# A change to a kernel

A Trainium2 kernel in Tile for eight cores. Each change is traced through the code before it is run; then its result is given, and at the end why.

## The inputs

From the reference program:

~~~python
D_MODEL = 1024
BATCH = 1
SEQ = 1024
DEPTH = 1
CHUNK = 64
Q_BLOCK = 128
A_HEADS = 8
A_HEAD_DIM = 64
A_WIDTH = A_HEADS * A_HEAD_DIM
IDX_HEADS = 8
IDX_DIM = 64
TOPK_MAX = 256
REL_BUCKETS = 32
REL_MAX_DIST = 128
B_WIDTH = 512
CONV_K = 31
PLE_DIM = 256
EPS = 1e-6
IN_SIZES = (A_WIDTH, A_WIDTH, A_WIDTH, A_WIDTH,
            IDX_HEADS * IDX_DIM, IDX_DIM, IDX_HEADS,
            2 * B_WIDTH, B_WIDTH,
            D_MODEL, D_MODEL)
IN_WIDTH = 4 * A_WIDTH + IDX_HEADS * IDX_DIM + IDX_DIM + IDX_HEADS + 3 * B_WIDTH + 2 * D_MODEL
kernel_name = "hybrid_dsa_conformer_gated_block"
_first_inputs = setup_float32
_narrow_inputs = setup_float32
~~~

The reference program's inputs, by name, type and shape, before any split over the cores:

~~~text
x: bfloat16 [1, 1024, 1024]
p: bfloat16 [1, 1, 1024, 256]
norm_in_g: bfloat16 [1, 1024]
w_in: bfloat16 [1, 1024, 6216]
conv_w: bfloat16 [1, 31, 1, 512]
conv_b: bfloat16 [1, 512]
conv_ln_g: bfloat16 [1, 512]
conv_ln_b: bfloat16 [1, 512]
w_branch_a: bfloat16 [1, 512, 1024]
w_branch_b: bfloat16 [1, 512, 1024]
w_out: bfloat16 [1, 1024, 1024]
ple_norm_g: bfloat16 [1, 1024]
w_ple_gate: bfloat16 [1, 1024, 1024]
w_ple_proj: bfloat16 [1, 256, 1024]
rel_bias: bfloat16 [32, 8]
final_norm_g: bfloat16 [1024]
~~~

## The kernel

This version passes the check below.

~~~python
import numpy as np
import ml_dtypes
import concourse.bass as bass
from concourse import mybir
from concourse.replica_groups import get_cc_xor_peer_info
ALL = ("core_a", "core_b", "hbm")
BF = mybir.dt.bfloat16
FH = mybir.dt.float16
F32 = mybir.dt.float32
ACTF = mybir.ActivationFunctionType
ALU = mybir.AluOpType
AX = mybir.AxisListType
GROUPS = [list(range(8))]
BIG = 1.0e30
NT = 16
TOPK = 256.0
def input_shard_spec():
    return {"x": (None, ALL, None), "p": (None, None, ALL, None)}
def _bucket_onehot():
    import math
    rel = np.arange(384) - 255
    half, max_exact = 16, 8
    base = np.where(rel > 0, half, 0)
    n = np.abs(rel)
    nf = np.maximum(n, 1).astype(np.float32)
    large = max_exact + (
        np.log(nf / np.float32(max_exact)).astype(np.float32)
        / np.float32(math.log(128 / max_exact))
        * np.float32(half - max_exact)
    ).astype(np.int32)
    large = np.minimum(large, half - 1)
    b = base + np.where(n < max_exact, n, large)
    oh = np.zeros((32, 384), np.float32)
    oh[b, np.arange(384)] = 1.0
    oh[15] -= 1.0
    return oh.astype(ml_dtypes.bfloat16)
class _Ordered:
    def __init__(self, tc, engine):
        self._tc, self._engine = tc, engine
    def __getattr__(self, name):
        call = getattr(self._engine, name)
        def ordered(*args, **kwargs):
            ins = call(*args, **kwargs)
            if hasattr(ins, "ins"):
                self._tc.keep_in_program_order(ins)
            return ins
        return ordered
def kernel(tc, ins, outs):
    nc = tc.nc
    x, p, w_in = ins["x"], ins["p"], ins["w_in"]
    out = outs[0]
    V, S, G, T, Q = nc.vector, nc.scalar, nc.gpsimd, nc.tensor, nc.sync
    bf = lambda a: np.ascontiguousarray(a.astype(ml_dtypes.bfloat16))
    c_onehot = nc.inline_tensor(_bucket_onehot(), name="c_onehot")
    c_mask = nc.inline_tensor(
        bf(np.where(np.arange(1792) < 896, -BIG, 0.0)[None, :]), name="c_mask")
    pw2 = (1.0 + 2.0**-12) * (2.0 ** -np.arange(1, NT + 2))
    c_pow2 = nc.inline_tensor(np.tile(pw2.astype(np.float32), (128, 1)), name="c_pow2")
    with (
        tc.sbuf_pool(name="c", bufs=1) as C,
        tc.psum_pool(name="ps", bufs=4) as PS,
        tc.psum_pool(name="pb", bufs=2) as PB,
        tc.psum_pool(name="pa", bufs=1) as PA,
        tc.tile_pool(name="dr", bufs=1, space=bass.MemoryType.DRAM) as DR,
    ):
        def ps(shape, dt=F32):
            return PS.tile(shape, dt, name="psf", tag="psf")
        def pb_(shape, dt=F32):
            return PB.tile(shape, dt, name="psb", tag="psb")
        xo = C.tile([128, 1024], BF, name="xo")
        Q.dma_start(out=xo[:], in_=x[0, :, :])
        pid = nc.sync.partition_id()
        pidv = nc.vector.partition_id()
        pida = nc.scalar.partition_id()
        g8 = C.tile([8, 128], BF, name="g8")
        Q.dma_start(out=g8[:], in_=ins["norm_in_g"][0, :].rearrange("(k p) -> k p", p=128))
        w_kw = C.tile([128, 8, 72], BF, name="w_kw")
        kp = lambda ap: ap.rearrange("(k p) c -> p k c", p=128)
        Q.dma_start(out=w_kw[:], in_=kp(w_in[0, :, 2560:2632]))
        kT = C.tile([128, 8, 1024], FH, name="kT")
        w_qi = C.tile([128, 8, 512], BF, name="w_qi", tag="w_qi")
        Q.dma_start(out=w_qi[:], in_=kp(w_in[0, :, 2048:2560]))
        def shard(dst, c0, n):
            Q.dma_start(out=dst, in_=kp(w_in[0, :, bass.ds(pid * n + c0, n)]))
        w_q = C.tile([128, 8, 512], BF, name="w_q", tag="w_q")
        Q.dma_start(out=w_q[:, :, 0:256], in_=kp(w_in[0, :, 0:256]))
        cw = C.tile([33, 128], BF, name="cw")
        G.memset(cw[:], 0.0)
        for b in range(2):
            Q.dma_start(out=cw[1 - b : 32 - b, b * 64 : b * 64 + 64], in_=ins["conv_w"][0, :, 0, bass.ds(pid * 64, 64)])
            Q.dma_start(out=cw[32:33, b * 64 : b * 64 + 64], in_=ins["conv_b"][0:1, bass.ds(pid * 64, 64)])
        maskb = C.tile([128, 1024], BF, name="maskb")
        Q.dma_start(out=maskb[:, 0:896], in_=c_mask[0:1, bass.ds(pid * 128, 896)].to_broadcast([128, 896]))
        pow2 = C.tile([128, NT + 1], F32, name="pow2")
        S.dma_start(out=pow2[:], in_=c_pow2[:, :])
        onehot = C.tile([32, 384], BF, name="onehot")
        S.dma_start(out=onehot[:], in_=c_onehot[:, :])
        rb = C.tile([32, 8], BF, name="rb")
        S.dma_start(out=rb[:], in_=ins["rel_bias"][:, :])
        dum = C.tile([128, 512], FH, name="dum")
        G.memset(dum[:], 0.0)
        mhalf = C.tile([128, 1], F32, name="mhalf")
        V.memset(mhalf[:], -0.5)
        neg = C.tile([128, 1], F32, name="neg")
        V.memset(neg[:], -1.0)
        ones = C.tile([128, 128], BF, name="ones")
        V.memset(ones[:], 1.0)
        ident = C.tile([128, 128], BF, name="ident")
        G.affine_select(ident[:], ones[:], pattern=[[-1, 128]], compare_op=ALU.is_equal, fill=0.0,
                        base=0, channel_multiplier=1)
        identh = C.tile([128, 128], FH, name="identh")
        V.tensor_copy(identh[:], ident[:])
        flip = C.tile([128, 128], BF, name="flip")
        G.affine_select(flip[:], ones[:], pattern=[[1, 128]], compare_op=ALU.is_equal, fill=0.0,
                        base=-127, channel_multiplier=1)
        V.memset(maskb[:, 896:1024], 0.0)
        V.memset(maskb[0:64, 960:1024], -BIG)
        acc = [PA.tile([128, 512], F32, name=f"acc{n}", tag=f"acc{n}") for n in range(2)]
        for _ in range(8):
            T.matmul(acc[0][:], dum[:, 0:128], dum[:], start=True, stop=True)
        kix2 = C.tile([64, 16, 128], FH, name="kix2")
        hTall = C.tile([128, 8, 8, 128], FH, name="hTall")
        vv = C.tile([128, 8, 8, 66], FH, name="vv")
        crecv = C.tile([128, 8, 64], FH, name="crecv")
        grb = C.tile([128, 8, 256], FH, name="grb")
        gra = C.tile([128, 8, 128], FH, name="gra")
        cc_cm = tc.collective(
            replica_groups=GROUPS,
            shared_outs=[kix2[:], hTall[:], kT[0:64], vv[:], crecv[:], grb[:], gra[:]], sems=7)
        cc = cc_cm.__enter__()
        junk = C.tile([128, 1024], BF, name="junk")
        junka = C.tile([128, 1024], BF, name="junka")
        ss2 = C.tile([128, 2], F32, name="ss2")
        S.activation(junka[:, 0:512], xo[:, 0:512], ACTF.Square, accum_out=ss2[:, 0:1])
        V.tensor_tensor_reduce(junk[:, 512:1024], xo[:, 512:1024], xo[:, 512:1024], 1.0, 0.0,
                               ALU.mult, ALU.add, ss2[:, 1:2])
        ms = C.tile([128, 1], F32, name="ms")
        V.tensor_tensor(ms[:], ss2[:, 0:1], ss2[:, 1:2], ALU.add)
        V.tensor_scalar(ms[:], ms[:], 1.0 / 1024, 1e-6, ALU.mult, ALU.add)
        r_o = C.tile([128, 1], F32, name="r_o")
        G.tensor_tensor(r_o[:], ms[:], mhalf[:], ALU.pow)
        gT = C.tile([128, 8], F32, name="gT")
        pg = ps([128, 8], BF)
        T.transpose(pg[:], g8[:], ident[0:8, 0:8])
        S.copy(gT[:], pg[:])
        hn = C.tile([128, 1024], FH, name="hn")
        hT = C.tile([128, 8, 128], FH, name="hT")
        for half in range(2):
            sl = slice(half * 512, half * 512 + 512)
            V.tensor_scalar(hn[:, sl], xo[:, sl], r_o[:], None, ALU.mult)
            pt = [ps([128, 2, 128], FH) for _ in range(2)]
            for k in range(4):
                kk = half * 4 + k
                T.transpose(pt[k // 2][:, k % 2, :], hn[:, kk * 128 : kk * 128 + 128], identh[:])
            for k in range(2):
                S.mul(hT[:, half * 4 + k, :], pt[0][:, k, :], gT[:, half * 4 + k : half * 4 + k + 1])
            c = slice(half * 4 + 2, half * 4 + 4)
            V.tensor_tensor(hT[:, c, :], pt[1][:], gT[:, c].unsqueeze(2).to_broadcast([128, 2, 128]), ALU.mult)
        for _ in range(2):
            T.matmul(acc[0][:], hT[:, 0, :], dum[:], start=True, stop=True)
        pk = ps([64, 128])
        for k in range(8):
            T.matmul(pk[:], w_kw[:, k, 0:64], hT[:, k, :], start=(k == 0), stop=(k == 7))
        kix_my = C.tile([64, 128], FH, name="kix_my")
        V.tensor_copy(kix_my[:], pk[:])
        for d in range(2):
            with tc.high_priority():
                cc.remote_dma_broadcast_einops(kix2[:, d * 8 : d * 8 + 8, :], kix_my[:], remote_sem=cc.sems[0],
                                               repeat="R p f -> S p R f")
        cc.wait_inc(cc.sems[0], 32, acquire=[kix2[:]])
        with tc.high_priority():
            cc.remote_dma_broadcast_einops(hTall[:], hT[:], remote_sem=cc.sems[1], repeat="R p k f -> S p R k f")
        cc.wait_inc(cc.sems[1], 16, acquire=[hTall[:]])
        pw = ps([128, 8])
        for k in range(8):
            T.matmul(pw[:], hT[:, k, :], w_kw[:, k, 64:72], start=(k == 0), stop=(k == 7))
        wabs = C.tile([128, 8], F32, name="wabs")
        S.activation(wabs[:], pw[:], ACTF.Abs)
        wsg = C.tile([128, 8], F32, name="wsg")
        V.tensor_scalar(wsg[:], pw[:], 0.0, 2.0, ALU.is_ge, ALU.mult)
        V.tensor_scalar(wsg[:], wsg[:], -1.0, None, ALU.add)
        wmx = C.tile([128, 1], F32, name="wmx")
        V.tensor_reduce(wmx[:], wabs[:], AX.X, ALU.max)
        V.tensor_scalar(wmx[:], wmx[:], 1e-30, 64.0, ALU.max, ALU.mult)
        V.reciprocal(wmx[:], wmx[:])
        V.tensor_scalar(wabs[:], wabs[:], wmx[:], None, ALU.mult)
        dsg = C.tile([128, 8, 128], FH, name="dsg")
        for h in range(8):
            V.tensor_scalar(dsg[:, h, :], identh[:], wsg[:, h : h + 1], None, ALU.mult)
        qix = C.tile([128, 4, 128], FH, name="qix")
        for _ in range(2):
            T.matmul(acc[0][:], hT[:, 7, :], dum[:], start=True, stop=True)
        pq = ps([128, 4, 128])
        for m in range(4):
            for k in range(8):
                T.matmul(pq[:, m, :], w_qi[:, k, m * 128 : m * 128 + 128], hT[:, k, :],
                         start=(k == 0), stop=(k == 7))
        S.copy(qix[:], pq[:])
        qT = [C.tile([128, 2, 128], FH, name=f"qT{g}") for g in range(2)]
        def queries(g):
            pq2 = ps([128, 2, 128])
            for m in range(2):
                for k in range(8):
                    c0 = (2 * g + m) * 128
                    T.matmul(pq2[:, m, :], w_q[:, k, c0 : c0 + 128], hT[:, k, :], start=(k == 0), stop=(k == 7))
            return pq2
        def keep_q(g, pq2):
            S.mul(qT[g][:], pq2[:], 0.125)
        pq0 = queries(0)
        for _ in range(4):
            T.matmul(acc[0][:], w_q[:, 7, 128:256], dum[:], start=True, stop=True)
        cwT = C.tile([128, 34], F32, name="cwT")
        pcw = ps([128, 34], BF)
        T.transpose(pcw[:, 0:33], cw[:], ident[0:33, 0:33])
        kixr = C.tile([128, 8, 128], FH, name="kixr")
        S = _Ordered(tc, S)
        for n in range(2):
            for b in range(2):
                copy, at = (V.tensor_copy, pidv) if n == 0 else (S.copy, pida)
                copy(kixr[b * 64 : b * 64 + 64, n * 4 : n * 4 + 4], kix2[:, bass.ds(at + 1 + 4 * n, 4), :])
        keep_q(0, pq0)
        S.copy(cwT[:, 0:33], pcw[:, 0:33])
        def gate(dst, after):
            G.tensor_copy(dst, after)
        def wload(src, kt, c0, n, name, after, tag=None):
            t = C.tile([128, kt, n], BF, name=name, tag=tag or name)
            if after is not None:
                gate(t[0:1, 0, 0:1], after)
            Q.dma_start(out=t[:], in_=kp(src[0, :, c0 : c0 + n]))
            return t
        g1 = kix2[0:1, 15, 0:1]
        w_gl = C.tile([128, 8, 128], BF, name="w_gl")
        gate(w_gl[0:1, 0, 0:1], g1)
        shard(w_gl[:, :, 0:64], 2632, 64)
        shard(w_gl[:, :, 64:128], 2632 + 512, 64)
        w_kv = C.tile([128, 8, 128], BF, name="w_kv", tag="w_kv")
        gate(w_kv[0:1, 0, 0:1], g1)
        shard(w_kv[:, :, 0:64], 512, 64)
        shard(w_kv[:, :, 64:128], 1024, 64)
        gate(w_q[0:1, 0, 256:257], g1)
        Q.dma_start(out=w_q[:, :, 256:512], in_=kp(w_in[0, :, 256:512]))
        w_gb = C.tile([128, 8, 256], BF, name="w_gb")
        gate(w_gb[0:1, 0, 0:1], g1)
        shard(w_gb[:, :, 0:128], 5192, 128)
        shard(w_gb[:, :, 128:192], 1536, 64)
        shard(w_gb[:, :, 192:256], 3656, 64)
        w_ga = C.tile([128, 8, 128], BF, name="w_ga")
        gate(w_ga[0:1, 0, 0:1], g1)
        shard(w_ga[:], 4168, 128)
        po = C.tile([128, 256], BF, name="po")
        gate(po[0:1, 0:1], g1)
        Q.dma_start(out=po[:], in_=p[0, 0, :, :])
        gp8 = C.tile([8, 128], BF, name="gp8")
        gate(gp8[0:1, 0:1], g1)
        Q.dma_start(out=gp8[:], in_=ins["ple_norm_g"][0, :].rearrange("(k p) -> k p", p=128))
        w_pp = wload(ins["w_ple_proj"], 2, 0, 1024, "w_pp", g1)
        def bload(name, n, after, tag=None):
            t = C.tile([128, n], BF, name="b_" + name, tag=tag or "b_" + name)
            if after is not None:
                gate(t[0:1, 0:1], after)
            src = ins[name]
            src = src[0:1, :] if len(src.shape) == 2 else src[None, :]
            Q.dma_start(out=t[:], in_=src.to_broadcast([128, n]))
            return t
        ln_g = bload("conv_ln_g", 512, g1)
        ln_b = bload("conv_ln_b", 512, g1)
        cwh = C.tile([128, 32], BF, name="cwh")
        gate(cwh[0:1, 0:1], g1)
        G.tensor_scalar(cwh[:], cwT[:, 0:32], 0.5, None, ALU.mult)
        dg = C.tile([128, 32, 64], BF, name="dg")
        for b in range(2):
            G.affine_select(dg[b * 64 : b * 64 + 64], cwh[b * 64 : b * 64 + 64].unsqueeze(2).to_broadcast([64, 32, 64]),
                            pattern=[[0, 32], [-1, 64]], compare_op=ALU.is_equal, fill=0.0, base=0,
                            channel_multiplier=1)
        T, V, G = (_Ordered(tc, engine) for engine in (T, V, G))
        rl = C.tile([128, 8, 1024], FH, name="rl", tag="big16")
        s = C.tile([128, 1024], F32, name="s")
        hi = C.tile([128, 2], F32, name="hi")
        nlo = C.tile([128, 2], F32, name="nlo")
        pend = []
        def score_sum(n, h):
            sl = slice(n * 512, n * 512 + 512)
            T.matmul(acc[n][:], dsg[:, h, :], rl[:, h, sl], start=(h == 0), stop=(h == 7))
        def top(n):
            sl = slice(n * 512, n * 512 + 512)
            V.tensor_tensor_reduce(s[:, sl], acc[n][:], maskb[:, sl], 1.0, -3e38, ALU.add, ALU.max, hi[:, n : n + 1])
        def bottom(n):
            sl = slice(n * 512, n * 512 + 512)
            V.tensor_tensor_reduce(junk[:, sl], maskb[:, sl], acc[n][:], 1.0, -3e38, ALU.subtract, ALU.max,
                                   nlo[:, n : n + 1])
        for grp in range(4):
            n = grp // 2
            if grp == 3:
                top(0)
            sl = slice(n * 512, n * 512 + 512)
            for hp in range(grp % 2 * 2, grp % 2 * 2 + 2):
                pds = [(pb_ if (n * 4 + hp) % 3 == 2 else ps)([128, 512]) for _ in range(2)]
                for b in range(2):
                    T.matmul(pds[b][:], qix[b * 64 : b * 64 + 64, hp, :], kixr[b * 64 : b * 64 + 64, n * 4 : n * 4 + 4, :],
                             start=True, stop=True)
                S.activation(rl[:, 2 * hp, sl], pds[0][:], ACTF.Relu, scale=wabs[:, 2 * hp : 2 * hp + 1])
                if (n, hp) == (1, 1):
                    S.activation(rl[:, 2 * hp + 1, sl], pds[1][:], ACTF.Relu, scale=wabs[:, 2 * hp + 1 : 2 * hp + 2])
                else:
                    V.tensor_scalar(rl[:, 2 * hp + 1, sl], pds[1][:], 0.0, wabs[:, 2 * hp + 1 : 2 * hp + 2],
                                    ALU.max, ALU.mult)
                pend.append((n, 2 * hp))
                pend.append((n, 2 * hp + 1))
            while len(pend) > 4:
                score_sum(*pend.pop(0))
        while pend:
            score_sum(*pend.pop(0))
        top(1)
        bottom(1)
        with tc.high_priority():
            nlo1 = nlo[:, 1:2]
            rng = C.tile([128, 1], F32, name="rng")
            V.scalar_tensor_tensor(rng[:], hi[:, 0:1], hi[:, 1:2], nlo1, ALU.max, ALU.add)
            nslk = C.tile([128, 1], F32, name="nslk")
            V.scalar_tensor_tensor(nslk[:], rng[:], -(2.0**-13), nlo1, ALU.mult, ALU.subtract)
            wid = C.tile([128, NT + 1], F32, name="wid")
            V.tensor_scalar(wid[:], pow2[:], rng[:], None, ALU.mult)
            one = lambda name: C.tile([128, 1], F32, name=name, bufs=3)
            e = wid[:, 0:1]
            ub = nslk
            for i in range(NT):
                last = i == NT - 1
                c1, e2, ub2 = one("c1"), one("e"), one("ub")
                V.scalar_tensor_tensor(junk[:], s[:], e, ub[:].to_broadcast([128, 1024]), ALU.subtract, ALU.is_ge,
                                       accum_out=c1[:])
                V.scalar_tensor_tensor(ub2[:], e, ub[:], wid[:, i : i + 1] if last else wid[:, i + 1 : i + 2],
                                       ALU.add, ALU.subtract)
                V.tensor_scalar(e2[:], c1[:], TOPK - 0.5, wid[:, i : i + 1], ALU.is_ge, ALU.mult)
                e, ub = e2[:], ub2
            t1 = one("t1")
            V.tensor_tensor(t1[:], e, ub[:], ALU.add)
            M = C.tile([128, 1024], BF, name="M")
            V.tensor_scalar(M[:], s[:], t1[:], BIG, ALU.is_lt, ALU.mult)
        rs = C.tile([128, 1], F32, name="rs")
        G.tensor_scalar(rs[:], r_o[:], 1.0, None, ALU.min)
        rsh = C.tile([128, 1], F32, name="rsh")
        G.tensor_scalar(rsh[:], rs[:], 0.5, None, ALU.mult)
        ep4 = C.tile([128, 1], F32, name="ep4")
        G.tensor_tensor(ep4[:], rs[:], rs[:], ALU.mult)
        ep1 = C.tile([128, 1], F32, name="ep1")
        G.tensor_scalar(ep1[:], ep4[:], 1e-6, None, ALU.mult)
        G.tensor_scalar(ep4[:], ep4[:], 4e-6, None, ALU.mult)
        cT = C.tile([128, 512, 2], FH, name="cT")
        G.memset(cT[:], 0.0)
        fold = C.tile([128, 64], FH, name="fold")
        for b in range(2):
            G.tensor_copy(fold[b * 64 : b * 64 + 64], identh[b * 64 : b * 64 + 64, b * 64 : b * 64 + 64])
        kmy = C.tile([64, 16, 128], FH, name="kmy")
        vT = C.tile([64, 8, 128], FH, name="vT")
        vmy = C.tile([128, 16, 66], FH, name="vmy")
        G.memset(vmy[:, :, 64:66], 2.0)
        u2 = C.tile([128, 528], BF, name="u2")
        G.memset(u2[:, 0:15], 0.0)
        for n in range(2):
            pu = pb_([128, 512])
            for k in range(8):
                T.matmul(pu[:], w_gl[:, k, :], hTall[:, n * 4 : n * 4 + 4, k, :], start=(k == 0), stop=(k == 7))
            th = C.tile([64, 256, 2], FH, name="th", bufs=2)
            S.activation(th[:], pu[64:128].rearrange("p (a b) -> p a b", b=2), ACTF.Tanh, scale=0.5)
            lin = C.tile([64, 256, 2], FH, name="lin", bufs=2)
            S.copy(lin[:], pu[0:64].rearrange("p (a b) -> p a b", b=2))
            G.tensor_tensor(th[:], th[:], lin[:], ALU.mult)
            for b in range(2):
                G.tensor_tensor(u2[b * 64 : b * 64 + 64, 15 + n * 256 : 271 + n * 256], th[:, :, b], lin[:, :, b], ALU.add)
        tab = C.tile([8, 384], BF, name="tab")
        pbt = ps([8, 384])
        T.matmul(pbt[:], rb[:], onehot[:], start=True, stop=True)
        S.copy(tab[:], pbt[:])
        tabd = DR.tile([8, 384], BF, name="tabd")
        Q.dma_start(out=tabd[:], in_=tab[:])
        Hk = C.tile([128, 8, 256], BF, name="Hk")
        win = tabd[:, 0:256]
        Q.dma_start(out=Hk[:], in_=bass.AP(win.tensor, win.offset, [[1, 128], [384, 8], [1, 256]]))
        for n in range(2):
            pp = ps([128, 4, 128])
            for k in range(8):
                T.matmul(pp[:], w_kv[:, k, :], hTall[:, n * 4 : n * 4 + 4, k, :], start=(k == 0), stop=(k == 7))
            S.copy(kmy[:, n * 4 : n * 4 + 4, :], pp[0:64])
            G.tensor_copy(kmy[:, 8 + n * 4 : 12 + n * 4, :], kmy[:, n * 4 : n * 4 + 4, :])
            S.copy(vT[:, n * 4 : n * 4 + 4, :], pp[64:128])
        def windows(t, n, step):
            ap = t[:, 1:9, 0:step]
            return bass.AP(ap.tensor, ap.offset, [list(ap.ap[0]), [step, 8], [1, n]])
        with tc.high_priority():
            cc.remote_dma_broadcast_einops(kT[0:64], windows(kmy, 1024, 128), remote_sem=cc.sems[2],
                                           rearrange="R p S f -> S p R f")
        cc.wait_inc(cc.sems[2], 16, acquire=[kT[0:64]])
        pq1 = queries(1)
        pv = ps([128, 8, 64], FH)
        for r in range(8):
            T.transpose(pv[:, r, :], vT[:, r, :], identh[0:64, 0:64])
        S.copy(vmy[:, 0:8, 0:64], pv[:])
        G.tensor_copy(vmy[:, 8:16, 0:64], vmy[:, 0:8, 0:64])
        with tc.high_priority():
            cc.remote_dma_broadcast_einops(vv[:].rearrange("p h a f -> p h (a f)"), windows(vmy, 528, 66),
                                           remote_sem=cc.sems[3], rearrange="R p S f -> S p R f")
        cc.wait_inc(cc.sems[3], 16, acquire=[vv[:]])
        keep_q(1, pq1)
        w_bb = wload(ins["w_branch_b"], 4, 0, 1024, "w_bb", vmy[0:1, 15, 0:1])
        S.copy(kT[64:128, 3], kT[0:64, 3])
        for h in (5, 7, 1):
            G.tensor_copy(kT[64:128, h], kT[0:64, h])
        pc = pb_([128, 512])
        for d in range(16):
            T.matmul(pc[:], dg[:, 2 * d : 2 * d + 2, :].rearrange("p a c -> p (a c)"), u2[:, d : d + 512],
                     start=(d == 0), stop=(d == 15))
        for b in range(2):
            S.activation(cT[b * 64 : b * 64 + 64, :, 1 - b], pc[b * 64 : b * 64 + 64], ACTF.Identity,
                         bias=cwT[b * 64 : b * 64 + 64, 32:33])
        Lb = C.tile([128, 8, 1024], FH, name="Lb", tag="big16")
        raw = {}
        def logits(m, keep=True):
            for n in range(2):
                pl = [ps([128, 512]) for _ in range(2)]
                for b in range(2):
                    bs = slice(b * 64, b * 64 + 64)
                    T.matmul(pl[b][:], qT[m // 2][bs, m % 2, :], kT[bs, 2 * m + b, n * 512 : n * 512 + 512],
                             start=True, stop=(n == 0))
                for b in range(2):
                    if n == 1:
                        T.matmul(pl[b][:, 256:512], flip[:], Hk[:, 2 * m + b, :], start=False, stop=True)
                    if keep:
                        S.mul(Lb[:, 2 * m + b, n * 512 : n * 512 + 512], pl[b][:], -1.0)
                    raw[2 * m + b, n] = pl[b]
        gsb = C.tile([128, 8, 256], FH, name="gsb")
        def gates_b(rp, keep=True):
            pgt = pb_([128, 2, 256])
            for r in range(2):
                for k in range(8):
                    T.matmul(pgt[:, r, :], hTall[:, 2 * rp + r, k, :], w_gb[:, k, :], start=(k == 0), stop=(k == 7))
            pgts[rp] = pgt
            if keep:
                keep_gates(rp)
        pgts = {}
        def keep_gates(rp):
            pgt = pgts[rp]
            S.activation(gsb[:, 2 * rp : 2 * rp + 2, 0:128], pgt[:, :, 0:128], ACTF.Tanh, scale=0.5)
            tz = C.tile([128, 2, 128], FH, name="tz", bufs=2)
            S.activation(tz[:], pgt[:, :, 128:256], ACTF.Tanh, scale=0.5)
            zr = C.tile([128, 2, 128], FH, name="zr", bufs=2)
            S.copy(zr[:], pgt[:, :, 128:256])
            G.tensor_scalar(tz[:], tz[:], 1.0, None, ALU.add)
            G.tensor_tensor(gsb[:, 2 * rp : 2 * rp + 2, 128:256], tz[:], zr[:], ALU.mult)
        gates_b(0, False)
        pct = pb_([128, 8, 64])
        for r in range(8):
            T.matmul(pct[:, r, :], cT[:, r * 64 : r * 64 + 64, :].rearrange("p m a -> p (m a)"), fold[:], start=True, stop=True)
        csend = C.tile([128, 8, 64], FH, name="csend")
        S.copy(csend[:], pct[:])
        cc.remote_dma_broadcast_einops(crecv[:], csend[:], remote_sem=cc.sems[4], rearrange="R p S f -> S p R f")
        cc.wait_inc(cc.sems[4], 16, acquire=[crecv[:]])
        w_ba = wload(ins["w_branch_a"], 4, 0, 1024, "w_ba", csend[0:1, 7, 0:1], "w_qi")
        w_o = C.tile([128, 8, 1024], BF, name="w_o")
        def load_o(n, after):
            sl = slice(n * 512, n * 512 + 512)
            gate(w_o[0:1, 0, n * 512 : n * 512 + 1], after)
            Q.dma_start(out=w_o[:, :, sl], in_=kp(ins["w_out"][0, :, sl]))
        load_o(0, csend[0:1, 7, 0:1])
        keep_gates(0)
        logits(1)
        gpT = C.tile([128, 8], F32, name="gpT")
        pgp = ps([128, 8], BF)
        T.transpose(pgp[:], gp8[:], ident[0:8, 0:8])
        S.copy(gpT[:], pgp[:])
        pTt = C.tile([128, 2, 128], BF, name="pTt")
        ptt = pb_([128, 2, 128], BF)
        for k in range(2):
            T.transpose(ptt[:, k, :], po[:, k * 128 : k * 128 + 128], ident[:])
        S.copy(pTt[:], ptt[:])
        gates_b(1)
        logits(2)
        crf = crecv[:].rearrange("p a b -> p (a b)")
        mean = C.tile([128, 3], F32, name="mean")
        S.activation(junka[:, 0:512], crf, ACTF.Identity, accum_out=mean[:, 0:1])
        G.tensor_scalar(mean[:, 1:2], mean[:, 0:1], -1.0 / 512, None, ALU.mult)
        gates_b(2)
        S.activation(junka[:, 512:1024], crf, ACTF.Square, bias=mean[:, 1:2], accum_out=mean[:, 2:3])
        lv = C.tile([128, 1], F32, name="lv")
        G.tensor_scalar(lv[:], mean[:, 2:3], 1.0 / 512, 1e-6, ALU.mult, ALU.add)
        lr = C.tile([128, 1], F32, name="lr")
        G.tensor_tensor(lr[:], lv[:], mhalf[:], ALU.pow)
        nml = C.tile([128, 1], F32, name="nml")
        G.tensor_tensor(nml[:], lr[:], mean[:, 1:2], ALU.mult)
        logits(3)
        gates_b(3)
        with tc.high_priority():
            cc.remote_dma_broadcast_einops(grb[:], gsb[:], remote_sem=cc.sems[5], rearrange="R p S f -> S p R f")
        cc.wait_inc(cc.sems[5], 16, acquire=[grb[:]])
        load_o(1, gsb[0:1, 7, 255:256])
        logits(0, False)
        cs = C.tile([128, 512], F32, name="cs", tag="hn")
        G.tensor_scalar(cs[:], crf, lr[:], nml[:], ALU.mult, ALU.add)
        G.tensor_tensor(cs[:], cs[:], ln_g[:], ALU.mult)
        G.tensor_tensor(cs[:], cs[:], ln_b[:], ALU.add)
        mx = C.tile([128, 8], F32, name="mx")
        mx2 = C.tile([128, 4], F32, name="mx2")
        PP = C.tile([128, 4, 1024], FH, name="PP", tag="w_q")
        am = C.tile([128, 512], FH, name="am")
        rc = C.tile([128, 8], F32, name="rc")
        pos = [PA.tile([128, 512], F32, name=f"pos{n}", tag=f"acc{n}") for n in range(2)]
        po_of = lambda h, a, b: pos[h % 2][:, (h // 2) * 66 + a : (h // 2) * 66 + b]
        za = grb[:, :, 128:192]
        gsa = C.tile([128, 8, 128], FH, name="gsa")
        tcs = C.tile([128, 512], FH, name="tcs")
        cz = C.tile([128, 512], FH, name="cz", tag="csend")
        tgb = grb[:, :, 0:128]
        by64 = lambda ap: ap.rearrange("p (a b) -> p a b", b=64)
        by128 = lambda ap: ap.rearrange("p (a b) -> p a b", b=128)
        lms = {}
        def soft(h):
            Lm = C.tile([128, 1024], F32, name="Lm", bufs=2)
            if h < 2:
                for n in range(2):
                    sl = slice(n * 512, n * 512 + 512)
                    V.tensor_tensor_reduce(Lm[:, sl], raw[h, n][:], M[:, sl], 1.0, -3e38, ALU.subtract, ALU.max,
                                           mx2[:, 2 * h + n : 2 * h + n + 1])
                V.scalar_tensor_tensor(mx[:, h : h + 1], mx2[:, 2 * h : 2 * h + 1], mx2[:, 2 * h + 1 : 2 * h + 2], neg[:],
                                       ALU.max, ALU.mult)
            else:
                V.tensor_tensor_reduce(Lm[:], Lb[:, h, :], M[:], 1.0, 3e38, ALU.add, ALU.min, mx[:, h : h + 1])
            lms[h] = Lm
        def expo(h):
            S.activation(PP[:, h % 2], lms[h][:], ACTF.Exp, bias=mx[:, h : h + 1], scale=1.0 if h < 2 else -1.0)
        PT = lambda h: by128(PP[:, 2 + h % 2])
        pts = {}
        def turn(h):
            pts[h] = [ps([128, 4, 128], FH) for _ in range(2)] if h == 7 else [ps([128, 8, 128], FH)]
            per = 8 // len(pts[h])
            for jj in range(8):
                T.transpose(pts[h][jj // per][:, jj % per, :], PP[:, h % 2, jj * 128 : jj * 128 + 128], identh[:])
        def keep(h, half=None):
            if h == 7:
                (S.copy, V.tensor_copy)[half](PT(h)[:, half * 4 : half * 4 + 4], pts[h][half][:])
            else:
                (S.copy if h in (2, 4) else V.tensor_copy)(PT(h), pts[h][0][:])
        def weigh(h):
            for jj in range(8):
                T.matmul(po_of(h, 0, 66), PT(h)[:, jj, :], vv[:, h, jj, :], start=(jj == 0), stop=(jj == 7))
        def head_out(h):
            V.reciprocal(rc[:, h : h + 1], po_of(h, 64, 65))
            V.scalar_tensor_tensor(am[:, h * 64 : h * 64 + 64], po_of(h, 0, 64), rc[:, h : h + 1], za[:, h, :],
                                   ALU.mult, ALU.mult)
        pga = {}
        def gate_a(r):
            if r % 4 == 0:
                pga[r // 4] = pb_([128, 4, 128])
            for k in range(8):
                T.matmul(pga[r // 4][:, r % 4, :], hTall[:, r, k, :], w_ga[:, k, :], start=(k == 0), stop=(k == 7))
        def keep_ga(n):
            S.activation(gsa[:, 4 * n : 4 * n + 4], pga[n][:], ACTF.Tanh, scale=0.5)
        def branch_b(step):
            if step == 0:
                S.activation(tcs[:], cs[:], ACTF.Tanh, scale=0.5)
                G.tensor_scalar(tcs[:], tcs[:], 1.0, 0.25, ALU.add, ALU.mult)
                G.tensor_tensor(cs[:], tcs[:], cs[:], ALU.mult)
            if step == 1:
                G.tensor_tensor(by64(cz[:]), by64(cs[:]), grb[:, :, 192:256], ALU.mult)
        czT = C.tile([128, 4, 128], FH, name="czT")
        aT = C.tile([128, 4, 128], FH, name="aT")
        yb = C.tile([128, 8, 128], FH, name="yb")
        e = C.tile([128, 1024], FH, name="e", tag="maskb")
        xr = C.tile([128, 1024], F32, name="xr", tag="s")
        pcz = []
        def turn_cz():
            pt = pb_([128, 4, 128], FH)
            for k in range(4):
                T.transpose(pt[:, k, :], cz[:, k * 128 : k * 128 + 128], identh[:])
            pcz.append(pt)
        def rowmm(pm, lT, ks, w, n, last):
            for k in ks:
                T.matmul(pm, lT[:, k, :], w[:, k, n * 512 : n * 512 + 512], start=(k == 0), stop=(k == last))
        pyb = {}
        def branch_b_mm(n):
            pyb[n] = pb_([128, 512])
            rowmm(pyb[n][:], czT, range(4), w_bb, n, 3)
        def keep_yb(n):
            sl = slice(n * 4, n * 4 + 4)
            V.scalar_tensor_tensor(yb[:, sl], tgb[:, sl, :], 1.0, by128(pyb[n][:]), ALU.add, ALU.mult)
        pes = {}
        def embed(n):
            pes[n] = pb_([128, 512])
            rowmm(pes[n][:], pTt, range(2), w_pp, n, 1)
        def keep_e(n):
            S.mul(e[:, n * 512 : n * 512 + 512], pes[n][:], rsh[:])
        def send_ga():
            with tc.high_priority():
                cc.remote_dma_broadcast_einops(gra[:], gsa[:], remote_sem=cc.sems[6], rearrange="R p S f -> S p R f")
            cc.wait_inc(cc.sems[6], 16, acquire=[gra[:]])
            cc_cm.__exit__(None, None, None)
        pat = []
        def turn_a(k0, k1):
            if k0 == 0:
                pat.append(ps([128, 4, 128], FH))
            for k in range(k0, k1):
                T.transpose(pat[0][:, k, :], am[:, k * 128 : k * 128 + 128], identh[:])
        def keep_a(k0, k1):
            S.copy(aT[:, k0:k1], pat[0][:, k0:k1])
        pya = {}
        def branch_a(n, ks):
            if ks[0] == 0:
                pya[n] = ps([128, 512])
            rowmm(pya[n][:], aT, ks, w_ba, n, 3)
        yg = C.tile([128, 8, 128], FH, name="yg", tag="dg")
        tga = gra[:]
        def merge(q):
            bl = slice(q * 2, q * 2 + 2)
            V.scalar_tensor_tensor(yg[:, bl, :], tga[:, bl, :], 1.0,
                                   by128(pya[q // 2][:, q % 2 * 256 : q % 2 * 256 + 256]), ALU.add, ALU.mult)
        soft(0)
        embed(0)
        keep_e(0)
        for r in range(4):
            gate_a(r)
        expo(0)
        turn(0)
        soft(1)
        keep_ga(0)
        soft(2)
        keep(0)
        gate_a(4)
        gate_a(5)
        weigh(0)
        expo(1)
        expo(2)
        branch_b(0)
        branch_b(1)
        turn(1)
        soft(3)
        gate_a(6)
        gate_a(7)
        turn(2)
        head_out(0)
        expo(3)
        keep(1)
        turn(3)
        soft(4)
        keep_ga(1)
        send_ga()
        w_pg = wload(ins["w_ple_gate"], 8, 0, 1024, "w_pg", gsa[0:1, 7, 127:128], "hTall")
        g_fin = bload("final_norm_g", 1024, gsa[0:1, 7, 127:128], "w_gl")
        weigh(1)
        keep(2)
        embed(1)
        weigh(2)
        expo(4)
        soft(5)
        head_out(1)
        turn_cz()
        keep_e(1)
        turn(4)
        keep(3)
        expo(5)
        V.tensor_copy(czT[:], pcz[0][:])
        head_out(2)
        weigh(3)
        soft(6)
        keep(4)
        branch_b_mm(1)
        soft(7)
        expo(6)
        weigh(4)
        turn(5)
        branch_b_mm(0)
        turn(6)
        expo(7)
        head_out(3)
        keep(5)
        turn_a(0, 2)
        head_out(4)
        weigh(5)
        turn(7)
        keep(6)
        keep_a(0, 2)
        head_out(5)
        weigh(6)
        keep(7, 1)
        turn_a(2, 3)
        keep(7, 0)
        head_out(6)
        keep_a(2, 3)
        weigh(7)
        head_out(7)
        branch_a(0, [0, 1, 2])
        keep_yb(0)
        keep_yb(1)
        turn_a(3, 4)
        keep_a(3, 4)
        branch_a(1, [0, 1])
        branch_a(0, [3])
        branch_a(1, [2])
        branch_a(1, [3])
        for n in range(2):
            G.tensor_scalar(xr[:, n * 512 : n * 512 + 512], xo[:, n * 512 : n * 512 + 512], rs[:], None, ALU.mult)
        mT = C.tile([128, 8, 128], FH, name="mT", tag="hT")
        pmo = [PA.tile([128, 512], F32, name=f"pmo{m}", tag=f"acc{m}")[:] for m in range(2)]
        def turn_m(q):
            pt = (pb_ if q < 2 else ps)([128, 2, 128])
            for k in range(2):
                for y in (yb, yg):
                    T.matmul(pt[:, k, :], y[:, 2 * q + k, :], identh[:], start=(y is yb), stop=(y is yg))
            (V.tensor_copy if q == 3 else S.copy)(mT[:, 2 * q : 2 * q + 2, :], pt[:])
        def out_mm(m, q):
            rowmm(pmo[m], mT, range(2 * q, 2 * q + 2), w_o, m, 7)
        for q in range(4):
            merge(q)
        for q in range(3):
            turn_m(q)
        out_mm(0, 0)
        turn_m(3)
        for q in range(1, 4):
            out_mm(0, q)
        for q in range(2):
            out_mm(1, q)
        x2h = C.tile([128, 1024], FH, name="x2h", tag="dsg")
        x2e = C.tile([128, 1024], FH, name="x2e")
        h2T = C.tile([128, 8, 128], FH, name="h2T", tag="kixr")
        ssx = C.tile([128, 2], F32, name="ssx")
        pieces = [(0, 512), (512, 256), (768, 256)]
        pmg = [ps([128, w]) for c0, w in pieces]
        m2 = C.tile([128, 1], F32, name="m2")
        rt = C.tile([128, 1], F32, name="rt")
        def gate_mm(m, n):
            c0, w = pieces[m]
            for k in range(n * 4, n * 4 + 4):
                T.matmul(pmg[m][:], h2T[:, k, :], w_pg[:, k, c0 : c0 + w], start=(k == 0), stop=(k == 7))
        pts2 = {}
        def second(n):
            cl = slice(n * 512, n * 512 + 512)
            V.scalar_tensor_tensor(x2h[:, cl], pmo[n], rsh[:], xr[:, cl], ALU.mult, ALU.add)
            V.tensor_tensor(x2e[:, cl], x2h[:, cl], e[:, cl], ALU.add)
        def turn_2(n):
            pt = [alloc([128, 2, 128], FH) for alloc in (ps, pb_)]
            for k in range(4):
                T.transpose(pt[k // 2][:, k % 2, :], x2h[:, (n * 4 + k) * 128 : (n * 4 + k) * 128 + 128], identh[:])
            for k in range(4):
                kk = n * 4 + k
                if k >= 2:
                    S.mul(h2T[:, kk], pt[1][:, k - 2], gpT[:, kk : kk + 1])
                else:
                    V.tensor_scalar(h2T[:, kk], pt[0][:, k], gpT[:, kk : kk + 1], None, ALU.mult)
        def squares(n):
            cl = slice(n * 512, n * 512 + 512)
            S.activation(junka[:, cl], x2h[:, cl], ACTF.Square, scale=0.0625, accum_out=ssx[:, n : n + 1])
        second(0)
        squares(0)
        turn_2(0)
        for q in range(2, 4):
            out_mm(1, q)
        second(1)
        squares(1)
        G.tensor_tensor(m2[:], ssx[:, 0:1], ep4[:], ALU.add)
        G.tensor_tensor(m2[:], m2[:], ssx[:, 1:2], ALU.add)
        G.tensor_tensor(rt[:], m2[:], mhalf[:], ALU.pow)
        gate_mm(0, 0)
        turn_2(1)
        gate_mm(1, 0)
        gate_mm(0, 1)
        gate_mm(1, 1)
        gate_mm(2, 0)
        gate_mm(2, 1)
        tg = C.tile([128, 1024], FH, name="tg", tag="vT")
        x3 = C.tile([128, 1024], FH, name="x3", tag="kix2")
        ssy = C.tile([128, 3], F32, name="ssy")
        x3g = C.tile([128, 1024], F32, name="x3g", tag="s")
        for i, (c0, w) in enumerate(pieces):
            cl = slice(c0, c0 + w)
            S.activation(tg[:, cl], pmg[i][:], ACTF.Tanh, scale=rt[:])
        for i, (c0, w) in enumerate(pieces):
            cl = slice(c0, c0 + w)
            V.tensor_tensor(tg[:, cl], tg[:, cl], e[:, cl], ALU.mult)
            V.tensor_tensor(x3[:, cl], x2e[:, cl], tg[:, cl], ALU.add)
            S.activation(junka[:, cl], x3[:, cl], ACTF.Square, scale=0.03125, accum_out=ssy[:, i : i + 1])
        m3 = C.tile([128, 2], F32, name="m3")
        V.tensor_tensor(x3g[:, 0:512], x3[:, 0:512], g_fin[:, 0:512], ALU.mult)
        G.tensor_tensor(m3[:, 0:1], ssy[:, 0:1], ep1[:], ALU.add)
        G.tensor_tensor(m3[:, 1:2], m3[:, 0:1], ssy[:, 1:2], ALU.add)
        V.tensor_tensor(x3g[:, 512:1024], x3[:, 512:1024], g_fin[:, 512:1024], ALU.mult)
        r3 = C.tile([128, 1], F32, name="r3")
        G.tensor_tensor(m3[:, 0:1], m3[:, 1:2], ssy[:, 2:3], ALU.add)
        G.tensor_tensor(r3[:], m3[:, 0:1], mhalf[:], ALU.pow)
        yo = C.tile([128, 1024], BF, name="yo", tag="M")
        ya = C.tile([128, 8, 1024], BF, name="ya", tag="big16")
        ones_in = lambda mask: bin(mask).count("1")
        with tc.collective(replica_groups=GROUPS, shared_outs=[ya[:]], sems=4) as cc2:
            cols = [slice(n * 256, n * 256 + 256) for n in range(4)]
            for n, sl in enumerate(cols):
                if n == 1:
                    S.mul(yo[:, sl], x3g[:, sl], r3[:])
                else:
                    V.tensor_scalar(yo[:, sl], x3g[:, sl], r3[:], None, ALU.mult)
            for arm in tc.SwitchCoreId([mybir.EngineType.Pool], n=128):
                r = arm.logical % 8
                to = get_cc_xor_peer_info(arm.logical, r)
                for n, sl in enumerate(cols):
                    cc2.remote_dma(ya[:, r, sl], yo[:, sl], remote_sem=cc2.sems[n], pid=to.peer_pid,
                                   routing_id=to.peer_routing_id, dma_engine_mask=to.peer_dma_mask)
                total = sum(ones_in(get_cc_xor_peer_info(arm.logical + q, q).peer_dma_mask) for q in range(8)) if r == 0 else 0
                for n, sl in enumerate(cols):
                    if total:
                        cc2.wait_inc(cc2.sems[n], total, acquire=[ya[:, :, sl]])
        with tc.If(pid == 0):
            for sl in cols:
                Q.dma_start(out=out[0, :, sl].rearrange("(r p) f -> p r f", p=128), in_=ya[:, :, sl])
~~~

## The check

Each version is built for the chip and then run in the instruction-level simulator with its race detector on. The run must end, and the outputs must be finite and agree with the reference within bounds. A version can fail by a data race, a semaphore race, a deadlock, NaN or inf, wrong values, a read of memory that it has not written, or a refusal by the build. The simulator fills memory that was never written with NaN and refuses most reads of bytes that still belong to an earlier tile. Tile gives a tile its slot at its first write; tiles of one tag take their slots in the order in which the code first writes them, while other ready work may be reordered; a deadlock over slots is found when the kernel is built.

## Change 1, to the kernel above

~~~diff
--- before.py
+++ after.py
@@ -71,7 +71,6 @@
         Q.dma_start(out=xo[:], in_=x[0, :, :])
         pid = nc.sync.partition_id()
         pidv = nc.vector.partition_id()
-        pida = nc.scalar.partition_id()
         g8 = C.tile([8, 128], BF, name="g8")
         Q.dma_start(out=g8[:], in_=ins["norm_in_g"][0, :].rearrange("(k p) -> k p", p=128))
         w_kw = C.tile([128, 8, 72], BF, name="w_kw")
@@ -206,9 +205,6 @@
             return pq2
         def keep_q(g, pq2):
             S.mul(qT[g][:], pq2[:], 0.125)
-        pq0 = queries(0)
-        for _ in range(4):
-            T.matmul(acc[0][:], w_q[:, 7, 128:256], dum[:], start=True, stop=True)
         cwT = C.tile([128, 34], F32, name="cwT")
         pcw = ps([128, 34], BF)
         T.transpose(pcw[:, 0:33], cw[:], ident[0:33, 0:33])
@@ -216,10 +212,7 @@
         S = _Ordered(tc, S)
         for n in range(2):
             for b in range(2):
-                copy, at = (V.tensor_copy, pidv) if n == 0 else (S.copy, pida)
-                copy(kixr[b * 64 : b * 64 + 64, n * 4 : n * 4 + 4], kix2[:, bass.ds(at + 1 + 4 * n, 4), :])
-        keep_q(0, pq0)
-        S.copy(cwT[:, 0:33], pcw[:, 0:33])
+                V.tensor_copy(kixr[b * 64 : b * 64 + 64, n * 4 : n * 4 + 4], kix2[:, bass.ds(pidv + 1 + 4 * n, 4), :])
         def gate(dst, after):
             G.tensor_copy(dst, after)
         def wload(src, kt, c0, n, name, after, tag=None):
@@ -306,10 +299,13 @@
                                     ALU.max, ALU.mult)
                 pend.append((n, 2 * hp))
                 pend.append((n, 2 * hp + 1))
+            if grp == 1:
+                S.copy(cwT[:, 0:33], pcw[:, 0:33])
             while len(pend) > 4:
                 score_sum(*pend.pop(0))
         while pend:
             score_sum(*pend.pop(0))
+        keep_q(0, queries(0))
         top(1)
         bottom(1)
         with tc.high_priority():
~~~

### Trace

1. Hunks in order.
 a. The `pida` line goes: one register value on the scalar engine.
 b. `pq0 = queries(0)` and four dummy matmuls into `acc[0]` go; these touched one `psf` slot and bank `acc0`.
 c. All four `kixr` copies become `V.tensor_copy` with `pidv`; `keep_q(0, pq0)` and `S.copy(cwT[:, 0:33], pcw[:, 0:33])` leave this place.
 d. The `cwT` copy reappears inside the score loop under `if grp == 1:`.
 e. `keep_q(0, queries(0))` follows the score sums, before `top(1)`.

2. `pida`. Is it named elsewhere? Its only use was `copy, at = ... (S.copy, pida)`, which hunk c replaces. No dangling name remains.

3. Dummy matmuls. `acc[0]` results of `dum` products were never read. The first real writer is `score_sum(0, 0)` with `start=(h == 0)`, which overwrites its full 512 columns and clears the bank's bits, as the Trainium skill's PSUM page describes for `first_mm`. Nothing depended on the removed products.

4. `kixr` copies. For n=0 the offset is `pidv + 1`, for n=1 `pidv + 5`, length 4. At core 0 the ranges are 1..4 and 5..8; at core 3, 4..7 and 8..11; at core 7, 8..11 and 12..15. `kix2` holds 16, so the last index 15 is inside. Operands are FH in SBUF: source partitions 0..63, destinations 0..63 and 64..127. Each copy has only one tensor input, so none of them can be the two-input instruction of the quadrant hang on the VectorE page. `kix2` arrives through `wait_inc(cc.sems[0], 32, acquire=[kix2[:]])`, unchanged; sends and increments are the same. Bounds hold.

5. `queries(0)` later. It reads `w_q[:, :, 0:256]`, loaded at the top, and `hT`, whose tag is reused only by `mT` much later. It needs one `psf` slot after the score loop; the `pds` tiles are freed by their relu reads. `T` and `S` are ordered there: T issues 16 matmuls, S then copies. `qT[0]` is first read in `logits(1)`, where `m // 2` = 0, far below. `qT[0]` is written in time.

6. `pcw` lives longer. It is written by `T.transpose(pcw[:, 0:33], ...)` before the loop and now read only after the grp 1 relus. `psf` has 4 slots. grp 0: hp 0 and hp 1 have (n*4+hp)%3 = 0 and 1, so both pairs use `ps`; grp 1: hp 2 uses `pb_`, hp 3 uses `ps`. Can the three other slots serve these? The first pair and one of the second take them; the fourth takes a slot freed by a hp 0 relu, provided any free slot may be taken. The language description speaks of slots from a free pool, so no cycle is forced; an allocator tied to strict rotation would make it possible. The printed code does not settle that, but it leaves a suspicion only.

7. Who writes `cwT` before each read? Readers are `G.tensor_scalar(cwh[:], cwT[:, 0:32], 0.5, None, ALU.mult)` and the later `bias=cwT[b * 64 : b * 64 + 64, 32:33]`. The second follows the loop. The first stands after the `ln_b` load and before `T, V, G = (_Ordered...)`; no hunk moves it. The only writer, `S.copy(cwT[:, 0:33], pcw[:, 0:33])`, is now in the loop, reached at grp = 1 (trips: grp 0 no, 1 yes, 2 and 3 no).

8. Could scheduling put the write ahead of the read? Dependencies are taken from the access history in the order traced: the `cwh` read comes first, so the later copy is a write after a read and must wait for it. `gate(cwh[0:1, 0:1], g1)` writes `cwh`, not `cwT`. The tag `cwT` has a single tile with no earlier write. Hence the read meets bytes that nobody wrote, for all 32 columns, on every schedule.

9. Consequence downstream: `cwh` would carry fill into `dg`, then the convolution matmuls and `crecv`. NaN outputs are a later effect; the read itself comes first.

10. Weighing. The `cwT` read before its only write is certain; the `psf` slot concern in step 6 is only possible. A builder that rejects a tile read before a slot exists would report the same fault earlier. The forecast is a failure by a read of never-written memory.

Verdict before the run: it reads memory that it has not written, or goes out of bounds (chance of passing: 3 in 100).

### Result

The version read memory that it had not written, or went out of bounds.

~~~text
concourse.bass_interp.WorkerFailure: Worker process crashed during simulation: 2 (exit code 1), 3 (exit code 1), 4 (exit code 1), 5 (exit code 1), 6 (exit code 1), 7 (exit code 1), 8 (exit code 1)
Worker 2 raised RuntimeError: Attempt to read data for sbuf tensor cwT_293 (id: 46) accessed memory that's uninitialized
(The other workers' errors are in this exception's `raised`, and on stderr.)
~~~

## Trying a fix

Step 7 of the trace found it, and step 8 showed that no schedule avoids it. The tensor `cwT_293` of worker 2's message is the tile `cwT`, read by the `cwh` scaling before its only writer under `if grp == 1:`. The repair needs that copy before the `cwh` line.

~~~diff
--- before.py
+++ after.py
@@ -214,4 +214,5 @@
             for b in range(2):
                 V.tensor_copy(kixr[b * 64 : b * 64 + 64, n * 4 : n * 4 + 4], kix2[:, bass.ds(pidv + 1 + 4 * n, 4), :])
+        S.copy(cwT[:, 0:33], pcw[:, 0:33])
         def gate(dst, after):
             G.tensor_copy(dst, after)
@@ -300,6 +301,4 @@
                 pend.append((n, 2 * hp))
                 pend.append((n, 2 * hp + 1))
-            if grp == 1:
-                S.copy(cwT[:, 0:33], pcw[:, 0:33])
             while len(pend) > 4:
                 score_sum(*pend.pop(0))
~~~

`cwT` columns 0 to 32 are now written before both readers, the `cwh` scaling and the bias of the convolution copy. `pcw` gives its `psf` slot back before the score loop, so the slot concern of step 6 goes too. The four `kixr` copies on the vector engine and the late `keep_q(0, queries(0))` stay; their bounds and order were recounted in steps 4 and 5. A second fault hidden by the first remains possible, but none is seen. Chance of passing: 93 in 100.

The patched version passed the check.

The run confirms the patch in the simulator; it was not run on a chip. It cures the fault: the `cwh` scaling now has a producer. The copy again stands ahead of the score loop's relus in the program order kept on the scalar engine, as in the kernel before the change. The patch gives up only the copy's place behind the `grp` 1 relus; the rest of the change stays. Moving the `cwh` and `dg` lines below the loop would also put the read after the write; it was not tried. The insertion and the removal were not tested apart.

## Why change 1 failed

Tile takes dependencies from the accesses in the order the code makes them, so a read placed before a tile's only write has no producer to wait for. Before the change the copy stood after the `kixr` copies and `keep_q(0, pq0)`, ahead of the `cwh` line. A chip would be harmed too: GpSimd would scale whatever SBUF held, and `dg` would carry it as convolution weights.

The trace in hindsight. The forecast was right, by the right cause; steps 7 and 8 decided it, and they hold. The count in step 6 holds too: 4 slots less one leaves 3, and two pairs need 4. The slot doubt of step 6 rested on a guess about the allocator; the failing program was built and reached simulation, so it closed no slot cycle. The patched version copies `pcw` out before the loop and lacks that doubt. Step 9's spread of NaN was not observed, since the run stopped at the read.

To carry over. When a copy that fills a tile is moved later, list every reader of that tile between the old and the new place; in Tile a read traced before the only write gets no producer.
